# A change to a kernel

A Trainium2 kernel in raw Bass. Each change is traced through the code before it is run; then its result is given, and at the end why.

## The inputs

From the reference program:

~~~python
D_MODEL = 1024
BATCH = 1
SEQ = 1024
DEPTH = 1
DEC_BATCH = 8
DEC_SEQ = 1
PAST_LEN = 4096
PAGE_SIZE = 128
N_GROUPS = 4
W_GRP = D_MODEL // N_GROUPS
HEAD_DIM = 64
H_A = W_GRP // HEAD_DIM
H_C = W_GRP // HEAD_DIM
H_M = 4
HEAD_DIM_M = W_GRP // H_M
G_B = 4
GB_DIM = W_GRP // G_B
CHUNK = 128
QBLK = 128
C_PAIRS = ((128, 1), (512, 4), (2048, 16))
C_WIN = 2048
N_MEM = 256
N_BUCKETS = 32
MAX_DIST = 2048
CONV_W = 3
D_FF = ((8 * D_MODEL // 3 + 127) // 128) * 128
FORGET_BIAS_MEAN = 2.0
EPS = 1e-6
NEG = -1e30
PROJ_WIDTHS = (W_GRP, W_GRP, W_GRP, H_A, W_GRP, W_GRP, W_GRP, W_GRP, W_GRP, W_GRP)
D_IN = sum(PROJ_WIDTHS)
kernel_name = 'hybrid_fox_sgu_dilated_mem_decoder_step'
_drawn_inputs = setup_inputs
def setup_inputs(seed: int = 0) -> dict:
    key = jax.random.key(seed)
    ks = iter(jax.random.split(key, 40))
    def nrm(shape, scale=1.0):
        return scale * jax.random.normal(next(ks), shape, jnp.float32)
    n_pages = PAST_LEN // PAGE_SIZE
    n_used = DEC_BATCH * n_pages
    n_pool = n_used + (n_used + 3) // 4
    cw = min(C_WIN, PAST_LEN)
    page_table = jax.random.permutation(next(ks), n_pool)[:n_used].reshape(DEC_BATCH, n_pages).astype(jnp.int32)
    return {
        'x_prompt': nrm((BATCH, SEQ, D_MODEL)),
        'x_sample': nrm((DEC_BATCH, DEC_SEQ, D_MODEL)),
        'mem_prompt': nrm((BATCH, N_MEM, D_MODEL)),
        'cache_a_k': nrm((DEPTH, n_pool, PAGE_SIZE, H_A, HEAD_DIM)),
        'cache_a_v': nrm((DEPTH, n_pool, PAGE_SIZE, H_A, HEAD_DIM)),
        'cache_a_logf': jax.nn.log_sigmoid(FORGET_BIAS_MEAN + nrm((DEPTH, n_pool, PAGE_SIZE, H_A))),
        'cache_c_k': nrm((DEPTH, DEC_BATCH, cw, H_C, HEAD_DIM)),
        'cache_c_v': nrm((DEPTH, DEC_BATCH, cw, H_C, HEAD_DIM)),
        'cache_mem_k': nrm((DEPTH, DEC_BATCH, N_MEM, H_M, HEAD_DIM_M)),
        'cache_mem_v': nrm((DEPTH, DEC_BATCH, N_MEM, H_M, HEAD_DIM_M)),
        'state_ffn_conv': nrm((DEPTH, DEC_BATCH, CONV_W - 1, 2 * D_FF)),
        'page_table': page_table,
        'norm_mix': 1.0 + nrm((DEPTH, D_MODEL), 0.02),
        'w_in': nrm((DEPTH, D_MODEL, D_IN), D_MODEL ** -0.5),
        'b_forget': FORGET_BIAS_MEAN + nrm((DEPTH, H_A), 0.5),
        'qk_gain': 1.0 + nrm((DEPTH, 6, HEAD_DIM), 0.02),
        'w_spatial': nrm((DEPTH, G_B, CHUNK, CHUNK), CHUNK ** -0.5),
        'b_spatial': 1.0 + nrm((DEPTH, G_B, CHUNK), 0.1),
        'rel_bias': nrm((N_BUCKETS, H_C), 0.1),
        'norm_mem': 1.0 + nrm((DEPTH, D_MODEL), 0.02),
        'w_mem_kv': nrm((DEPTH, D_MODEL, 2 * W_GRP), D_MODEL ** -0.5),
        'norm_out': 1.0 + nrm((DEPTH, D_MODEL), 0.02),
        'w_out': nrm((DEPTH, D_MODEL, D_MODEL), D_MODEL ** -0.5),
        'norm_ffn': 1.0 + nrm((DEPTH, D_MODEL), 0.02),
        'w_up': nrm((DEPTH, D_MODEL, 2 * D_FF), D_MODEL ** -0.5),
        'conv_w': nrm((DEPTH, CONV_W, 2 * D_FF), CONV_W ** -0.5),
        'conv_b': nrm((DEPTH, 2 * D_FF), 0.02),
        'w_down': nrm((DEPTH, D_FF, D_MODEL), D_FF ** -0.5),
    }
def setup_inputs(seed=0):
    import zlib
    import numpy as np
    out = dict(_drawn_inputs(seed))
    spreads = {}
    factors = {'norm_mix': 2.825,
     'norm_mem': 2.837,
     'norm_out': 3.573,
     'norm_ffn': 2.936,
     'conv_b': 5.106}
    for name, (base, spread) in spreads.items():
        noise = np.random.default_rng([zlib.crc32(name.encode()), seed]).standard_normal(out[name].shape)
        drawn = base * np.exp(spread * noise) if base else spread * noise
        out[name] = jnp.asarray(drawn.astype(out[name].dtype))
    for name, factor in factors.items():
        out[name] = (out[name] * factor).astype(out[name].dtype)
    return out
~~~

## The kernel

This version passes the check below. Parts that the changes do not touch are left out, as marked.

~~~python
import math
import numpy as np
import concourse.bass as bass
from concourse import mybir
from concourse.alu_op_type import AluOpType as ALU
from contextlib import ExitStack
P = 128
DM, SEQ, NSAMP, NMEM = 1024, 1024, 8, 256
COLS = NSAMP + SEQ
KC = DM // P
NT = SEQ // P
WG, HD, NH = 256, 64, 4
DFF = 2816
FT = DFF // P
# ... lines 15 to 21 left out
BLK = [(0, 512), (512, 260), (772, 512), (1284, 512), (1796, 512)]
# ... lines 23 to 72 left out
def build(nc, t):
# ... lines 74 to 78 left out
    with ctx:
# ... lines 80 to 187 left out
        XP = {0: 0, 3: 1, 4: 2, 1: 3, 5: 4, 6: 5, 2: 6, 7: 7}
# ... lines 189 to 209 left out
        upr.append(at("upr1", [P, 7, 512], f32, o6 - 14336)[0])
# ... lines 211 to 224 left out
        HK = FT // 2
# ... lines 226 to 231 left out
        w_a = [at(f"wa{k}", [P, 512], f32, wa_off[k])[0] for k in range(HK)]
        w_b = [at(f"wb{k}", [P, 512], f32, set1 + 2048 * k)[0] for k in range(HK)]
        bh, bl, wh, wl, wr = [], [], [], [], []
        for n, o5 in enumerate((set0, set0 + 8256, set0 + 16512, spare)):
            h_, o6 = at(f"bh{n}", [P, H2], f32r, o5)
            bh.append(h_)
            h_, o6 = at(f"bl{n}", [P, H2], f32r, o6)
            bl.append(h_)
            h_, o6 = at(f"wh{n}", [P, 512], f32r, o6)
            wh.append(h_)
            wr.append(at(f"wr{n}", [P, 512], f32, o6)[0])
            h_, o6 = at(f"wl{n}", [P, 512], f32r, o6)
            wl.append(h_)
        xq0, o6 = at("xq0", [P, 4, H2], f32, A1 + 2 * 4128)
        assert o6 == A2
        xq1, o6 = at("xq1", [P, 4, H2], f32, conv0)
        xq2, o6 = at("xq2", [P, 4, H2], f32, o6)
# ... lines 249 to 276 left out
        def S(name):
            if name not in sems:
                sems[name] = ctx.enter_context(nc.semaphore(name))
            return sems[name]
# ... lines 281 to 288 left out
        WID = [w for _, w in BLK] + [512]
# ... lines 290 to 307 left out
        TOK = [(t["mem"][0:P], P, 9), (t["mem"][P:2 * P], P, 10), (t["x_sample"], NSAMP, 0)] + \
# ... lines 309 to 325 left out
        def chunk_turns():
            turns = {u: [] for u in range(-1, NU)}
            for b in range(1, 5):
                for kc in range(KC):
                    turns[UI[(b - 1, kc if kc < 4 else 7)]].append(POS[b] * KC + kc)
# ... lines 331 to 342 left out
        for u_ in range(NU):
            acc_ += k_room[u_]
            while n_ < NKP and acc_ * NKP >= (n_ + 1) * sum(k_room.values()) * 0.999:
                K_AT[u_].append(n_)
# ... lines 347 to 349 left out
        K_ASK = {u: [n + 4 for n in K_AT.get(u - 1, ()) if n + 4 < NKP] for u in range(NU)}
# ... lines 351 to 355 left out
        def load_pages(sp, pool, seq, group, slot, pages=range(4), dst=ring, sem="ring_ld"):
# ... lines 357 to 361 left out
        def ck_rows(cache, c, b0):
            if c == 0:
                v = cache[0, b0:b0 + 4, 1920:2048]
            elif c == 1:
# ... lines 366 to 370 left out
        cm = [(DIL, c, b0) for b0 in (0, 4) for c in range(3)] + [(MEMG, c, b0) for b0 in (0, 4) for c in range(2)]
        NCM = len(cm)
        def cm_load(sp, dst, i, sem, key):
            g, c, b0 = cm[i]
            if g == DIL:
                src = ck_rows(t["cache_c_" + key], c, b0)
                n = CROWS[c]
            else:
                src = t["cache_mem_" + key][0, b0:b0 + 4, c * P:(c + 1) * P].rearrange("b r h e -> r b (h e)")
                n = P
            sp.dma_start(dst[0:n], src).then_inc(sem, 16)
        HEADS = [(ATT, hh) for hh in range(NH)] + [(MEMG, 0), (MEMG, 2)] + [(DIL, hh) for hh in range(NH)]
        PAIR = [0, 0, 1, 1, 2, 3, 4, 4, 5, 5]
        PAIR_GROUP = [ATT, ATT, MEMG, MEMG, DIL, DIL]
        STEPS = len(HEADS) * NT
        VCOL = [slice(0, HD + 1), slice(HD + 1, 2 * HD + 2)]
        DORD = [4, 5, 6, 7, 0, 1, 2, 3]
        S3_, S1_, S2_, S4_, A11_, A12_, A22_ = range(7)
        PROD = [("P1", 0)]
        for p in range(FT):
            PROD += [("P5", p), ("P6", p), ("P2", p), ("P7", p)] + ([("P1", p + 1)] if p + 1 < FT else []) \
                + [("P4", p), ("P3", p)]
        p_no = {x: n + 1 for n, x in enumerate(PROD)}
        NPROD = len(PROD)
        slotX, slotY, slotW, slotF = [0], [1], [2], [3]
        for p in range(FT):
            slotX.append(slotF[p]); slotY.append(slotW[p]); slotW.append(slotX[p]); slotF.append(slotY[p])
        PHASE = ["P1", "P2", "P6", "P7", "P4", "P5", "P3"]
        NSTEP = len(PHASE) * HK
        def step_of(phase, k):
            return PHASE.index(phase) * HK + k
        def col_half(c):
            return slice(0, H2) if c == 0 else slice(H2, COLS)
        def operand(st):
            ph, k = PHASE[st // HK], st % HK
            f = k if ph in ("P1", "P6", "P7", "P5") else HK + k
# ... lines 407 to 424 stand in the diff
            SUM_BEFORE[step_of("P5", k_) - 2].append(("T1", k_))
            SUM_BEFORE[step_of("P3", k_) - 1].append(("S4", k_))
        SUM_BEHIND[26].append(("x12", 0))
# ... lines 428 to 435 stand in the diff
        def xq(mi, ni):
            return scr_x2[4 * mi:4 * mi + 4, :, col_half(ni)].rearrange("d p c -> p d c")
        OUT_AT = {"P2": (xq0, 0, 0), "P6": (xq1, 0, 1), "P7": (xq2, 1, 1), "P4": (xq0, 1, 0), "P5": (xq2, 1, 1), "P3": (xq1, 0, 1)}
        XT = [7, 6, 5, 4, 3, 2, 1, 0, "S"]
        SX = {0: 0, 2: 1, 3: 2, 1: 3}
        qdil = oN[:, :, WG:2 * WG]
        OCOL = {ATT: 0, DIL: WG, MEMG: 3 * WG}
        ALTERNATE = [7, 0, 6, 1, 5, 2, 4, 3]
        ALTERNATE_0 = [6, 0, 7, 1, 5, 2, 4, 3]
        PREP_TWO = {0: "k0", 2: "k1", 4: "q1", 6: "q0"}
        PREP_MEM = {0: "k0", 2: "q0", 6: "q1"}
        def two(H):
            return HEADS[H][0] != MEMG
        def prep_piece(H, s):
            if H + 1 >= len(HEADS):
                return None
            return (PREP_TWO if two(H + 1) else PREP_MEM).get(s)
        def gcol(H, r0):
            return ssx[r0:r0 + HD, 11 + HEADS[H][0]:12 + HEADS[H][0]]
        def nblk(g):
            return qtile(g) + 1 if two(g // NT) else 4
        def qtile(g):
            H, s = divmod(g, NT)
            return s if not two(H) else ALTERNATE_0[s] if H == 0 else ALTERNATE[s] if H + 1 < len(HEADS) else NT - 1 - s
        big_to = [0]
        for g_ in range(STEPS):
            big_to.append(big_to[-1] + (nblk(g_) > 4))
        FIRST = {"k0": 4, "k1": 5, "q1": 6, "q0": 7}
        prep_list = [(H, p) for H in range(len(HEADS)) for p in ((PREP_TWO if two(H) else PREP_MEM).values() if H else FIRST)]
        PN = {k: i + 1 for i, k in enumerate(prep_list)}
        def pbank(H, piece):
            return FIRST[piece] if H == 0 else 7 if (H, piece) == (1, "k0") else 3
        NVA = NSAMP * PAGES // 4
        NV = NVA + NCM
        def vset(k):
            if k < NVA:
# ... lines 472 to 481 left out
        for k_ in range(32, NVA):
            v_step[k_] = max(v_step[k_], M0 + 6)
        V_AT = {}
        for k_, g_ in enumerate(v_step):
            V_AT.setdefault(g_, []).append(k_)
# ... lines 487 to 494 left out
        H2_ORDER = [f for k_ in range(HK) for f in ((k_, HK + k_) if k_ >= 4 else (HK + k_,))]
# ... lines 496 to 498 left out
        def wb_total(k):
            return 16 * len(range(k % 4, 3 + NT, 4)) + 16 * (k // 4 + 1)
# ... lines 501 to 503 left out
        for k_ in range(NV):
            if vset(k_)[2]:
                SET_END[v_step[k_]] = SET_END.get(v_step[k_], []) + [(vset(k_)[0], k_)]
# ... lines 507 to 513 left out
        def _(sp):
            sp.dma_start(prm_a[:, :], t["prm"][:, 0:PR["gain"][1]]).then_inc(S("prm_ld"), 16)
            def w_load(q):
                b, kc = divmod(q, KC)
                b -= 1
                src = t["w_in"][0, kc * P:(kc + 1) * P, BLK[b][0]:BLK[b][0] + WID[b]] if b >= 0 else \
# ... lines 520 to 522 left out
                sp.dma_start(wst[:, q % 4, 0:WID[b]], src).then_inc(S(f"stage_ld{q % 4}"), 16)
# ... lines 524 to 540 left out
            def tok_load(i):
                src, n, _ = TOK[i]
# ... lines 543 to 546 left out
                sp.dma_start(tok[i % 4][0:n], src).then_inc(S(f"tok_ld{i % 4}"), 16)
# ... lines 548 to 585 left out
            def v_load(hp):
# ... lines 587 to 589 left out
                src = (o_va, o_vc, o_mv)[grp][:, c:c + 2 * HD].rearrange("(t p) e -> p t e", p=P)
                sp.dma_start(vst[:, par, 0:nk, 1:1 + 2 * HD], src).then_inc(S(f"v_ld{par}"), 16)
# ... lines 592 to 599 left out
            def toe_load(dst, row, sem):
                r = row + 3 if row else 0
                src = scr_r[r:r + 1, 0:SEQ]
                sp.dma_start(dst, bass.AP(src.tensor, src.offset, [[1, P], [1, SEQ]])).then_inc(S(sem), 16)
# ... lines 604 to 759 left out
                x2_store(d)
                if d == KC - 1:
                    sp.wait_ge(S("mv_lo"), 12)
                    sums_load(1)
                    plain_load(1)
                if 4 <= d + 3 < KC:
                    sp.wait_ge(S("wo_split"), d + 2)
                    sp.dma_start(wost(d + 3)[:, :, :], t["w_outL"][DORD[d + 3]]).then_inc(S(f"wgt_ld{(d + 3) % 2}"), 16)
            sp.wait_ge(S("stat"), KC + 1)
            sp.dma_start(scr_rs[0:KC * P].rearrange("(p c) -> p c", p=P), rstd_bc[:, 0:KC]).then_inc(S("pre_ld"), 16)
            sp.dma_start(scr_rs[KC * P:COLS].rearrange("(p c) -> p c", c=1), rstd_bc[P - NSAMP:P, KC:KC + 1]).then_inc(S("pre_ld"), 16)
            sp.wait_ge(S("pre_ld"), 80)
            sp.dma_start(rstd_bc[:, :], bass.AP(scr_rs.tensor, scr_rs.offset, [[0, P], [1, COLS]])).then_inc(S("mid_ld"), 16)
            def act_store(p):
                sp.wait_ge(S("gated"), p + 1)
                if p:
                    sp.wait_ge(S("act_st"), 16 * p)
                sp.dma_start(scr_act[p], va[:, :]).then_inc(S("act_st"), 16)
            def act_load(f, full=False):
                sp.wait_ge(S("act_st"), 16 * (f + 1))
                if f >= 4:
                    sp.wait_ge(S(f"stage_ld{f % 4}"), act_total(f - 4))
                c = slice(0, COLS if full else H2)
                sp.dma_start(act_t[f][:, c], scr_act[f, :, c]).then_inc(S(f"stage_ld{f % 4}"), 16)
            def act_load2(f):
                i = H2_ORDER.index(f)
                if i >= 4:
                    sp.wait_ge(S(f"x_ld{i % 4}"), h2_total(i - 4))
                if i == 0:
                    sp.wait_ge(S("act_st"), 16 * (FT - 1))
                if f == FT - 1:
                    sp.wait_ge(S("act_st"), 16 * FT)
                sp.dma_start(act_t[f][:, col_half(1)], scr_act[f, :, col_half(1)]).then_inc(S(f"x_ld{i % 4}"), 16)
            def down_w(mi, f):
                return dnL[f, :, 512 * mi:512 * mi + 512]
            def wa_load(k):
# ... lines 796 to 805 stand in the diff
                n = RING_NO[st]
                sp.wait_ge(S("p_done"), NPROD + st - 3)
                sp.dma_start(wr[st % 4][:, :], down_w(mi, HK + k)).then_inc(S(f"ring_ld{n % 4}"), 16)
            def x_quarter(i, dst, mi, ni):
                if i:
                    sp.wait_ge(S("y_ld"), 16 * i)
                sp.dma_start(dst[:, :, :], xq(mi, ni)).then_inc(S("y_ld"), 16)
            def y_store(ph, j):
                buf, mi, ni = OUT_AT[ph]
                sp.wait_ge(S("x2_add"), KC + 4 * EVICT.index(ph) + j + 1)
                sp.dma_start(t["o_yT"][:, 4 * mi + j, col_half(ni)], buf[:, j, :]).then_inc(S("y_out"), 16)
            for c in range(FT):
                if c + 2 < FT:
                    sp.wait_ge(S("p_done"), p_no["P7", c])
                    sums_load(c + 2)
                if c == 1:
                    sp.wait_ge(S("x2_st"), 16 * KC)
                if c:
                    act_store(c - 1)
                if c + 2 < FT:
                    sp.wait_ge(S("p_done"), p_no["P4", c])
                    plain_load(c + 2)
                if c == FT - 2:
                    sp.wait_ge(S("p_done"), p_no["P1", FT - 1])
                    for f in range(4):
                        act_load(f, True)
                    sp.wait_ge(S("p_done"), p_no["P5", FT - 1])
                    for k in range(8):
                        wa_load(k)
            sp.wait_ge(S("p_done"), p_no["P2", FT - 1])
            for f in range(4, 8):
                act_load(f)
            sp.wait_ge(S("p_done"), p_no["P7", FT - 1])
            for f in range(8, 16):
                act_load(f)
            sp.wait_ge(S("p_done"), p_no["P3", FT - 1])
            for k in range(8, HK):
                wa_load(k)
            for f in range(16, 21):
                act_load(f)
            for f in H2_ORDER[0:7]:
                act_load2(f)
# ... lines 848 to 855 stand in the diff
            x_quarter(0, xq0, 0, 0)
            for st in range(HK, NSTEP):
# ... lines 858 to 869 stand in the diff
                if st == step_of("P6", 6):
                    sp.wait_ge(S("y_out"), 16 * 4)
                    x_quarter(3, xq0, 1, 0)
                if st == step_of("P5", 0):
                    for j in range(4):
                        y_store("P4", j)
                if st == step_of("P3", 3):
                    for j in range(4):
                        y_store("P5", j)
            for j in range(3):
                y_store("P3", j)
            for ch in range(2):
                sp.wait_ge(S("x2_add"), KC + 24 + ch)
                c0 = H2 + ch * HC
                sp.dma_start(t["o_yT"][:, 3, c0:c0 + HC], xq1[:, 3, ch * HC:(ch + 1) * HC]).then_inc(S("y_out"), 16)
            sp.wait_ge(S("out"), 48)
            sp.wait_ge(S("y_out"), 16 * 17)
        class PassTargets:
            def __init__(self, eng):
                self.eng, self.cur = eng, {}
            def wait(self, name, c):
                if c > self.cur.get(name, 0):
                    self.cur[name] = c
                    self.eng.wait_ge(S(name), c)
        def zview(k):
            return ps[0:rows(k), bank[k], :]
        def wait_zo_free(e, k):
            n = prompt_no[k]
            if n >= 4:
                m = [x for x in prompt_no if prompt_no[x] == n - 4][0]
                if m[0] == 2:
                    e.wait_ge(S("ob_ready"), m[1] + 1)
                done = sum(n_out[x[0]] for x in prompt_no if prompt_no[x] % 4 == n % 4 and prompt_no[x] < n and x[0] != 2)
                if done:
                    e.wait_ge(S(f"zo_out{n % 4}"), 16 * done)
        SBANK = lambda a: ps[:, 2 * a:2 * a + 2, :].rearrange("p b c -> p (b c)")
# ... lines 906 to 919 left out
        def _(pe):
# ... lines 921 to 965 left out
            def prep(H, piece):
                hp, i = PAIR[H], int(piece[1])
                src = (qst if piece[0] == "q" else kst)[:, hp % 2]
                bank_ = pbank(H, piece)
                if hp == 0:
                    src = qst0 if piece[0] == "q" else kst0
# ... lines 972 to 974 left out
                elif H > 0:
                    T_.wait("p_lo", PN[(H, piece)] - 1)
                nb = 2 if piece == "k0" and not two(H) else 4
                for j in range(nb):
                    m = pe.transpose(ps[:, bank_, j * P:(j + 1) * P], src[:, 4 * i + j, :], ident)
# ... lines 980 to 1026 left out
            def side_by_side(group):
                b = group[0][0]
                for kc in range(KC):
# ... lines 1030 to 1032 left out
                    for k in group:
# ... lines 1034 to 1042 left out
                        elif kc == KC - 1:
# ... lines 1044 to 1051 left out
            for u, k in enumerate(units):
# ... lines 1053 to 1068 left out
                for kc in range(KC):
# ... lines 1070 to 1082 left out
                    elif kc == KC - 1:
# ... lines 1084 to 1154 left out
            def turn(x):
# ... lines 1156 to 1167 left out
                for j in range(KC):
                    src = oS[:, j // 2, (j % 2) * P:(j % 2 + 1) * P] if tt == "S" else oN[:, tt, j * P:(j + 1) * P]
                    m = pe.transpose(OBANK(x, r)[:, j // 4, j % 4, :], src, ident[0:r, 0:r])
                m.then_inc(S("ot_pe"), 1)
            for g in range(STEPS + 3):
# ... lines 1173 to 1182 left out
                mine = V_AT.get(g, ())
# ... lines 1184 to 1284 left out
            T3 = lambda i: (hhi[:, i, half2], hlo[:, i, half2])
            B22 = lambda i: (hhi[:, 4 + i, half1], hlo[:, 4 + i, half1])
            T4 = lambda i: (hhi[:, 4 + i, half2], hlo[:, 4 + i, half2])
            def p1(p):
                pe.wait_ge(S("st_lo"), 3 * p + 1)
# ... lines 1290 to 1293 left out
                seven("P1", p, slotX[p], A11_, B11, True, (7,) * 4 if p == 0 else None)
            p1(0)
            for p in range(FT):
                f0 = p == 0
                pe.wait_ge(S("st_lo"), 3 * p + 2)
                if p:
                    pe.wait_ge(S("c_sum"), 5 * (p - 1) + 1)
                seven("P5", p, slotY[p], S1_, T1, True, (8,) * 4 if f0 else None)
                pe.wait_ge(S("st_lo"), 3 * p + 3)
                pe.wait_ge(S("copied"), 3 * p + 1)
                seven("P6", p, slotX[p], S2_, V, False, (9, 10, 12, 13) if f0 else None)
# ... lines 1305 to 1308 left out
                seven("P2", p, slotW[p], A12_, B21, True, (14, 14, 14, 15) if f0 else None)
# ... lines 1310 to 1316 left out
                seven("P7", p, slotX[p], S3_, T3, False)
# ... lines 1318 to 1320 left out
                seven("P4", p, slotX[p], A22_, T4, False, (11, 16, 19, 21) if f0 else None)
                pe.wait_ge(S("c_sum"), 5 * p + 2)
                seven("P3", p, slotY[p], S4_, B22, False)
            bank_of = [slotF[FT - 1], slotW[FT - 1], slotX[FT - 1], slotY[FT - 1]]
            def bank_free(ph, j):
                if ph == "P1":
                    pe.wait_ge(S("c_sum"), 5 * (FT - 1) + (-1, 1, 3, 4)[j])
                    return
                if ph == "P2":
                    pe.wait_ge(S("copied"), 3 * FT + j + 1)
                    return
                pe.wait_ge(S("x2_add"), KC + 4 * (PHASE.index(ph) - 2) + j + 1)
            FRESH = ("P1", "P6", "P5")
            for st in range(NSTEP):
                ph, k = PHASE[st // HK], st % HK
                n = st % 4
                pe.wait_ge(S("mv_lo"), MV0 + st + 1)
                pe.wait_ge(S("st_lo"), ST0 + st + 1)
                fresh = ph in FRESH
                for j in range(4):
# ... lines 1341 to 1343 left out
                    for ch in range(2):
# ... lines 1345 to 1347 left out
                        m = pe.matmul(out, lo_, bh[n][:, cs], start=False, stop=(k == HK - 1), skip_group_check=not fresh)
                        if k == HK - 1 and (j < 3 and ch == 1 or j == 3 and ch == 0 and st == NSTEP - 1):
# ... lines 1350 to 1352 left out
        def _(act):
# ... lines 1354 to 1365 left out
            def tok_square(i):
                _, n, c = TOK[i]
                act.wait_ge(S(f"tok_ld{i % 4}"), 16 * (i // 4 + 1))
# ... lines 1369 to 1406 left out
            def evict(u, k):
# ... lines 1408 to 1418 left out
                if b in COPY or b == 2:
                    if tt != "S":
                        wait_zo_free(act, k)
                    elif b == 1:
# ... lines 1423 to 1459 left out
            for u, k in enumerate(units[0:NU - 1]):
                evict(u, k)
# ... lines 1462 to 1568 left out
            evict(NU - 1, units[NU - 1])
            for g in range(STEPS + 4):
                for n, k in SET_END.get(g - 1, ()):
# ... lines 1572 to 1629 left out
            def scale_x2(d):
# ... lines 1631 to 1633 left out
                src = x2[:, XP[kc], :]
                act.activation(hgl[:, 0:COLS] if d == KC - 1 else src, src, ACT.Copy, scale=gain[:, 3, kc:kc + 1])\
                    .then_inc(S("hg"), 1)
            def x_high(dst, src):
                act.activation(dst, src, ACT.Copy).then_inc(S("mv_hi"), 1)
# ... lines 1639 to 1693 left out
            def u2_copy(c):
                act.wait_ge(S("p_done"), p_no["P6", c])
# ... lines 1696 to 1698 left out
            def u3_copy(c):
                act.wait_ge(S("p_done"), p_no["P7", c])
                copy_out(ug[:, half2], slotX[c])
            act.wait_ge(S("p_done"), p_no["P1", 0])
# ... lines 1703 to 1722 left out
            act.wait_ge(S("ms_pe"), 1)
            act.activation(rstd_bc[:, 0:KC + 1], ps[:, 6, 0:KC + 1], ACT.Sqrt, scale=1.0 / DM, bias=epsc[:, 0:1]).then_inc(S("ms_cp"), 1)
            u3_copy(0)
            w_vec(1)
            def tails(u, ft):
                act.activation(u10[:, ft, 0:2].unsqueeze(1), u[:, COLS - 2:COLS].unsqueeze(1), ACT.Copy)
                act.activation(u10[:, ft, 2:10].unsqueeze(1), u[:, 0:NSAMP].unsqueeze(1), ACT.Copy)
            def affine(dst, u, ft):
                act.activation(dst[:, NSAMP:COLS], u[:, NSAMP:COLS], ACT.Identity, scale=conv[:, 2, ft:ft + 1],
                               bias=conv[:, 3, ft:ft + 1]).then_inc(S("aff"), 1)
            def affine_g(p):
                act.wait_ge(S("c_sum"), 5 * p + 3)
                if p:
                    act.wait_ge(S("gated"), p)
                tails(ug, FT + p)
                affine(vg, ug, FT + p)
            def affine_a(p):
                act.wait_ge(S("c_sum"), 5 * p + 5)
                if p:
                    act.wait_ge(S("act_st"), 16 * p)
                tails(ua, p)
                affine(va, ua, p)
            def silu(p):
                act.wait_ge(S("tap"), 6 * p + 4)
                act.activation(vg[:, :], vg[:, :], ACT.Silu).then_inc(S("silu"), 1)
            def b_hi(st):
                ph, k = PHASE[st // HK], st % HK
                if st < 3:
                    act.wait_ge(S("p_done"), p_no["P3", FT - 2])
                elif st > 3:
                    act.wait_ge(S("p_done"), NPROD + st - 3)
                if ph in ("P1", "P2"):
                    f = k + (HK if ph == "P2" else 0)
                    act.wait_ge(S(f"stage_ld{f % 4}"), act_total(f))
                elif ph != "P7" and ph != "P3":
                    act.wait_ge(S("s_vec"), VEC_NO[{"P6": "T2", "P4": "T4", "P5": "T1"}[ph], k])
# ... lines 1759 to 1767 stand in the diff
                    act.wait_ge(S("s_vec"), VEC_NO["S1", k])
                act.activation(wh[st % 4][:, :], weight(st), ACT.Copy).then_inc(S("st_hi"), 1)
            def p1_copy(j):
                act.wait_ge(S("pair_done"), j + 1) if j < 3 else act.wait_ge(S("p_done"), NPROD + HK)
                b0 = 2 * (slotF, slotW, slotX, slotY)[j][FT - 1]
                act.activation(u_p1[:, j, :].rearrange("p (b c) -> p b c", b=2), ps[:, b0:b0 + 2, 0:HC], ACT.Copy)\
                    .then_inc(S("copied"), 1)
            for c in range(FT):
                more = c + 1 < FT
                if c:
                    if more:
                        w_plain(c + 1)
                    else:
                        b_hi(0)
                    affine_a(c - 1)
                    if more:
                        w_sums(c + 1)
                    else:
                        b_hi(1)
                    u2_copy(c)
                    if more:
                        w_vec(c + 1)
                    else:
                        w_hi(0)
                        w_hi(1)
                    silu(c - 1)
                    if not more:
                        b_hi(2)
                        w_hi(2)
                    u3_copy(c)
                if more:
                    act.wait_ge(S("p_done"), p_no["P1", c + 1])
                    act.wait_ge(S("c_sum"), 5 * c + 1)
                    copy_out(p1c[:, :], slotX[c + 1])
                affine_g(c)
            b_hi(3)
            w_hi(3)
# ... lines 1805 to 1815 stand in the diff
            def link(ins):
                chain[0] += 1
                ins.then_inc(S("dve_chain"), 1)
                dve.wait_ge(S("dve_chain"), chain[0])
            dve.memset(ssx[:, :], 1.0).then_inc(S("dve_set"), 1)
            dve.memset(fa[:, :], 0.0).then_inc(S("dve_set"), 1)
            dve.memset(epsc[:, :], EPS).then_inc(S("dve_set"), 1)
            dve.memset(lmask[:, :], 1.0).then_inc(S("dve_set"), 1)
            dve.wait_ge(S("dve_set"), 4)
            dve.memset(lmask[:, ::PAGES], 0.0).then_inc(S("dve_set"), 1)
            def tables():
                for s in (0, 2, 4):
                    link(dve.tensor_scalar(gq[:, s, :], gq[:, s, :], QSCALE, None, ALU.mult))
                dve.wait_ge(S("tab_ld"), 48)
                for j in range(3):
                    w = min(512, NR - 512 * j)
                    dve.wait_ge(S("rt_pe"), (1, 2, 6)[j])
                    dve.tensor_tensor(rtab[:, 512 * j:512 * j + w], ps[0:NH, (4, 7, 5)[j], 0:w], rtab[:, 512 * j:512 * j + w],
                                      ALU.add).then_inc(S("rtab"), 1)
                for c in range(3):
                    n = CROWS[c]
                    m = dve.tensor_scalar(bsamp[0:n, c, :], ps[0:n, 5, 256 + NH * c:256 + NH * c + NH],
                                          cv("lm")[0:n, c:c + 1], None, ALU.add)
                m.then_inc(S("rtab"), 1)
            dve.wait_ge(S("prm_ld"), 16)
            def split_lo(q):
                dve.wait_ge(S("w_hi"), q + 1)
                w = WAT[q // KC]
                dve.tensor_tensor(wlo[:, wslot(q), 0:w], wst[:, q % 4, 0:w], whi[:, wslot(q), 0:w].bitcast(f32),
                                  ALU.subtract).then_inc(S("w_split"), 1)
            def x_lo(i):
                dve.wait_ge(S("x_hi"), i + 1)
                c, w, kc, g = xwhere(i)
                dve.scalar_tensor_tensor(out=hlo[:, kc, c], in0=xslot(i), scalar=gain[:, g, kc:kc + 1],
                                         in1=hhi[:, kc, c].bitcast(f32), op0=ALU.mult, op1=ALU.subtract)\
                    .then_inc(S("x_split"), 1)
# ... lines 1852 to 2386 left out
            def x_low(dst, src, hi_, high=None):
                lows[0] += 1
                dve.wait_ge(S("mv_hi"), high or lows[0])
                dve.tensor_tensor(dst, src, hi_.bitcast(f32), ALU.subtract).then_inc(S("mv_lo"), 1)
# ... lines 2391 to 2411 left out
            def w_low(p, n, a, b):
                dve.wait_ge(S("st_hi"), 3 * p + n)
                dve.wait_ge(S("s_vec"), 2 * p + 2)
                dve.tensor_tensor(upl[p % 2][:, a:b, :], upr[p % 2][:, a:b, :], uph[p % 2][:, a:b, :].bitcast(f32), ALU.subtract).then_inc(S("st_lo"), 1)
# ... lines 2416 to 2477 left out
            def c11(p):
                dve.wait_ge(S("p_done"), p_no["P2", p])
# ... lines 2480 to 2494 left out
            def c21(p):
                dve.wait_ge(S("p_done"), p_no["P4", p])
                dve.scalar_tensor_tensor(out=c2(ug[:, half1]), in0=slot2(slotX[p]), scalar=-1.0, in1=c2(rstd_bc[:, half1]),
                                         op0=ALU.mult, op1=ALU.mult).then_inc(S("c_sum"), 1)
            def c12(p):
                dve.wait_ge(S("p_done"), p_no["P3", p])
# ... lines 2501 to 2520 left out
                dve.tensor_tensor(bl[st % 4][:, :], operand(st), bh[st % 4][:, :].bitcast(f32), ALU.subtract).then_inc(S("mv_lo"), 1)
            def w_lo(st):
                ph, k = PHASE[st // HK], st % HK
                dve.wait_ge(S("st_hi"), ST0 + st + 1)
                dve.tensor_tensor(wl[st % 4][:, :], weight(st), wh[st % 4][:, :].bitcast(f32), ALU.subtract).then_inc(S("st_lo"), 1)
            def ring_landed(st):
                n = RING_NO[st]
                dve.wait_ge(S(f"ring_ld{n % 4}"), ring_total(n))
                return wr[st % 4][:, :]
            def made(name, k):
                dve.wait_ge(S("s_vec"), VEC_NO[name, k])
            def summed(out, a, b, op):
                dve.tensor_tensor(out, a, b, op).then_inc(S("s_vec"), 1)
            def down_sum(name, k):
                top1, top2 = act_t[k][:, col_half(0)], act_t[k][:, col_half(1)]
                bot1, bot2 = act_t[HK + k][:, col_half(0)], act_t[HK + k][:, col_half(1)]
                wa, wb = w_a[k][:, :], w_b[k][:, :]
                if name == "T3":
                    if k >= 4:
                        i = H2_ORDER.index(k)
                        dve.wait_ge(S(f"x_ld{i % 4}"), h2_total(i))
                    else:
                        dve.wait_ge(S(f"stage_ld{k % 4}"), act_total(k))
                    i = H2_ORDER.index(HK + k)
                    dve.wait_ge(S(f"x_ld{i % 4}"), h2_total(i))
                    summed(top2, bot2, top2, ALU.subtract)
                if name == "T2":
                    made("T3", k)
                    dve.wait_ge(S("mv_lo"), MV0 + step_of("P1", k) + 1)
                    summed(top1, top1, top2, ALU.add)
                if name == "T4":
                    made("T2", k)
                    dve.wait_ge(S("mv_lo"), MV0 + step_of("P2", k) + 1)
                    summed(bot1, bot1, top1, ALU.subtract)
                if name == "T1":
                    made("T4", k)
# ... lines 2557 to 2563 stand in the diff
                    made("S3", k)
                    raw = ring_landed(step_of("P6", k))
                    summed(raw, raw, wa, ALU.subtract)
                if name == "S1":
                    made("S3", k)
                    raw = ring_landed(step_of("P4", k))
                    summed(wb, wb, raw, ALU.add)
                if name == "S2b":
                    dve.wait_ge(S("st_lo"), ST0 + step_of("P7", k) + 1)
                    summed(wa, wr[step_of("P4", k) % 4][:, :], wa, ALU.subtract)
                if name == "S4":
                    made("S2b", k)
                    raw = ring_landed(step_of("P3", k))
                    summed(raw, raw, wa, ALU.subtract)
                if name in ("x12", "x22", "x21"):
                    i, buf = {"x12": (2, xq1), "x22": (3, xq2), "x21": (4, xq0)}[name]
                    dve.wait_ge(S("y_ld"), 16 * i)
                    dve.wait_ge(S("copied"), 3 * FT + 4)
                    summed(buf[:, :, :], buf[:, :, :], u_p1[:, :, :], ALU.add)
            def evict(ph, j):
                e = EVICT.index(ph)
                end = (PHASE.index(ph) + 1) * HK
                dve.wait_ge(S("pair_done"), 3 * (e + 1) + j + 1) if j < 3 else dve.wait_ge(S("p_done"), NPROD + end)
                buf = OUT_AT[ph][0]
                if j == 0:
                    if ph == "P2":
                        dve.wait_ge(S("y_ld"), 16)
                    elif ph != "P5" and ph != "P3":
                        made({"P6": "x12", "P7": "x22", "P4": "x21"}[ph], 0)
                b0 = 2 * (slotF, slotW, slotX, slotY)[j][FT - 1]
                if ph == "P3" and j == 3:
                    dve.wait_ge(S("pair_done"), 3 * 7 + 1)
                    for ch in range(2):
                        if ch == 1:
                            dve.wait_ge(S("p_done"), NPROD + end)
                        q = buf[:, j, ch * HC:(ch + 1) * HC]
                        dve.tensor_tensor(q, ps[:, b0 + ch, 0:HC], q, ALU.add).then_inc(S("x2_add"), 1)
                    return
                q = c2(buf[:, j, :])
                dve.tensor_tensor(q, ps[:, b0:b0 + 2, 0:HC], q, ALU.add).then_inc(S("x2_add"), 1)
# ... lines 2604 to 2619 left out
                    taps(c - 1, ug, vg, FT + c - 1, 1)
                if more:
                    w_low(c + 1, 1, A11_, A22_ + 1)
                else:
                    b_lo(0)
                if c:
                    taps(c - 1, ua, va, c - 1, 2)
                c11(c)
                if c:
                    gated(c - 1)
                else:
                    dve.wait_ge(S("ms_cp"), 1)
                    dve.reciprocal(rstd_bc[:, 0:KC + 1], rstd_bc[:, 0:KC + 1]).then_inc(S("stat"), 1)
                if more:
                    w_low(c + 1, 2, S3_, S1_ + 1)
                else:
                    b_lo(1)
                c22(c)
                if c:
                    c22_scale(c)
                if more:
                    w_low(c + 1, 3, S2_, S4_ + 1)
                else:
                    w_lo(0)
                    w_lo(1)
                    b_lo(2)
                    w_lo(2)
                if c == 0:
                    c22_scale(c)
                c21(c)
                sample_g(c)
            c12(FT - 1)
            sample_a(FT - 1)
            b_lo(3)
            w_lo(3)
            taps(FT - 1, ug, vg, 2 * FT - 1, 1)
# ... lines 2656 to 2673 stand in the diff
        def _(pool):
            pool.memset(nhalf[:, :], -0.5).then_inc(S("pool_chain"), 1)
            chain = [1]
            def inverse_rms(out, src, width, done, value):
                r = src.shape[0]
                n = src.shape[1]
                pool.tensor_scalar(out, src, 1.0 / width, EPS, ALU.mult, ALU.add).then_inc(S("pool_chain"), 1)
                chain[0] += 1
                pool.wait_ge(S("pool_chain"), chain[0])
                pool.tensor_tensor(out, out, nhalf[0:r, 0:n], ALU.pow).then_inc(S(done), 1)
            pool.wait_ge(S("ca_ld"), 48)
            for i in range(2):
                pool.indirect_dma_start(out=lfp[:, i, :], out_offset=None, in_=lfpool,
                                        in_offset=bass.IndirectOffsetOnAxis(ap=pidx[:, i:i + 1], axis=0))\
                    .then_inc(S("lfp_ld"), 16)
            pool.wait_ge(S("x_sq"), 2)
            inverse_rms(rsx[:, 9:11], ssx[:, 9:11], DM, "rs_row", 1)
            def v_load(k):
                if k >= 4:
                    pool.wait_ge(S("v_used"), k - 3)
                if k < NVA:
                    pool.indirect_dma_start(out=vring[:, k % 4].rearrange("p r c -> p (r c)"), out_offset=None, in_=vrows,
                                            in_offset=bass.IndirectOffsetOnAxis(ap=gtab[:, 0, k:k + 1], axis=0))\
                        .then_inc(S(f"vr_ld{k % 4}"), 16)
                else:
                    cm_load(pool, vring[:, k % 4], k - NVA, S(f"vr_ld{k % 4}"), "v")
            for u, k in enumerate(units):
                if k == (0, "S"):
                    pool.wait_ge(S("x_sq"), 6)
                    inverse_rms(rsx[:, 0:4], ssx[:, 0:4], DM, "rs_row", 2)
                if k == (0, 3):
                    pool.wait_ge(S("x_sq"), len(TOK))
                    inverse_rms(rsx[:, 4:9], ssx[:, 4:9], DM, "rs_row", 3)
                    pool.wait_ge(S("const_ld"), 48)
                    pool.affine_select(out=wsT[:, :, :], in_=wsT[:, :, :], compare_op=ALU.is_ge, fill=0.0, base=0,
                                       pattern=[[0, NH], [1, P]], channel_multiplier=-1).then_inc(S("ws_mask"), 2)
# ... lines 2710 to 2815 left out
~~~

## The check

Each version is built for the chip and then run in the instruction-level simulator with its race detector on. The run must end, and the outputs must be finite and agree with the reference within bounds. A version can fail by a data race, a semaphore race, a deadlock, NaN or inf, wrong values, a read of memory that it has not written, or a refusal by the build. The simulator fills memory that was never written with NaN and refuses most reads of bytes that still belong to an earlier tile.

## Change 1, to the kernel above

~~~diff
--- before.py
+++ after.py
@@ -407,18 +407,18 @@
             return act_t[f][:, col_half(1 if ph in ("P7", "P3") else 0)]
         def weight(st):
             ph, k = PHASE[st // HK], st % HK
-            return (w_a[k] if ph in ("P1", "P7") else w_b[k] if ph == "P5" else wr[st % 4])[:, :]
+            return (w_a[k] if ph in ("P1", "P7") else w_b[k] if ph in ("P2", "P5") else wr[st % 4])[:, :]
         RING_NO = {}
-        for ph_ in ("P1", "P2", "P6", "P4", "P3"):
+        for ph_ in ("P1", "P6", "P4", "P3"):
             for k_ in range(HK):
                 RING_NO[step_of(ph_, k_)] = len(RING_NO)
         SUM_BEFORE = {st: [] for st in range(NSTEP)}
         SUM_BETWEEN = {st: [] for st in range(NSTEP)}
         SUM_BEHIND = {st: [] for st in range(NSTEP)}
         for k_ in range(HK):
-            SUM_BEFORE[5 + k_ if k_ < 6 else 2 * k_ - 1].append(("T3", k_))
-            SUM_BEHIND[5 + k_ if k_ < 6 else 2 * k_ - 1].append(("T2", k_))
-            SUM_BEHIND[13 + k_].append(("S3", k_))
+            SUM_BEFORE[6 + k_ if k_ < 5 else 2 * k_ + 1].append(("T3", k_))
+            SUM_BEHIND[6 + k_ if k_ < 5 else 2 * k_ + 1].append(("T2", k_))
+            SUM_BEHIND[14 + k_].append(("S3", k_))
             SUM_BEFORE[step_of("P6", k_) - 1].append(("S2", k_))
             SUM_BEFORE[step_of("P7", k_)].append(("T4", k_))
             SUM_BETWEEN[step_of("P4", k_)] += [("S1", k_), ("S2b", k_)]
@@ -428,8 +428,10 @@
         SUM_BEHIND[34].append(("x22", 0))
         SUM_BEHIND[38].append(("x21", 0))
         VEC_NO = {}
+        EVICT_AT = {step_of(ph_, HK - 1) + 2: ph_ for ph_ in PHASE[1:-1]}
         for st_ in range(NSTEP):
-            for x_ in SUM_BEFORE[st_] + SUM_BETWEEN[st_] + SUM_BEHIND[st_]:
+            first_, second_ = (SUM_BETWEEN, SUM_BEFORE) if st_ in EVICT_AT else (SUM_BEFORE, SUM_BETWEEN)
+            for x_ in first_[st_] + second_[st_] + SUM_BEHIND[st_]:
                 VEC_NO[x_] = 2 * FT + len(VEC_NO) + 1
         MV0, ST0 = 21, 3 * FT
         EVICT = ["P2", "P6", "P7", "P4", "P5", "P3"]
@@ -796,10 +798,13 @@
                 if k >= 4:
                     sp.wait_ge(S(f"ring_ld{k % 4}"), ring_total(k - 4))
                 sp.dma_start(w_a[k][:, :], down_w(0, k)).then_inc(S(f"ring_ld{k % 4}"), 16)
-            def wb_load(k):
-                if k >= 4:
-                    sp.wait_ge(S(f"tok_ld{k % 4}"), wb_total(k - 4))
-                sp.dma_start(w_b[k][:, :], down_w(1, k)).then_inc(S(f"tok_ld{k % 4}"), 16)
+            def wb_load(n):
+                if n >= 4:
+                    sp.wait_ge(S(f"tok_ld{n % 4}"), wb_total(n - 4))
+                if n >= HK:
+                    sp.wait_ge(S("st_lo"), ST0 + step_of("P2", n - HK) + 1)
+                src = down_w(0, HK + n) if n < HK else down_w(1, n - HK)
+                sp.dma_start(w_b[n % HK][:, :], src).then_inc(S(f"tok_ld{n % 4}"), 16)
             def ring_load(st):
                 ph, k = PHASE[st // HK], st % HK
                 mi = 1 if ph in ("P6", "P4") else 0
@@ -848,8 +853,10 @@
             act_store(FT - 1)
             sp.wait_ge(S("aff"), 2 * FT)
             sp.dma_start(t["o_u10"], u10[:, :, :]).then_inc(S("out"), 16)
-            for f in H2_ORDER[7:-1]:
-                act_load2(f)
+            for k in range(HK):
+                wb_load(k)
+                if k < 10:
+                    act_load2(H2_ORDER[7 + k])
             sp.wait_ge(S("act_st"), 16 * FT)
             act_load(21)
             act_load2(21)
@@ -858,12 +865,12 @@
                 ph, k = PHASE[st // HK], st % HK
                 if st in RING_NO:
                     ring_load(st)
-                if ph == "P2":
-                    if k == 1:
-                        x_quarter(1, xq1, 0, 1)
-                    if k == 3:
-                        x_quarter(2, xq2, 1, 1)
-                    wb_load(k)
+                if ph == "P2" and k == 1:
+                    x_quarter(1, xq1, 0, 1)
+                if ph == "P2" and k == 3:
+                    x_quarter(2, xq2, 1, 1)
+                if HK < st <= 2 * HK:
+                    wb_load(st - 1)
                 if st == step_of("P6", 3):
                     for j in range(4):
                         y_store("P2", j)
@@ -1759,9 +1766,11 @@
                 act.activation(bh[st % 4][:, :], operand(st), ACT.Copy).then_inc(S("mv_hi"), 1)
             def w_hi(st):
                 ph, k = PHASE[st // HK], st % HK
-                if ph in ("P1", "P2", "P4"):
+                if ph in ("P1", "P4"):
                     n = RING_NO[st]
                     act.wait_ge(S(f"ring_ld{n % 4}"), ring_total(n))
+                elif ph == "P2":
+                    act.wait_ge(S(f"tok_ld{k % 4}"), wb_total(k))
                 elif ph in ("P6", "P3"):
                     act.wait_ge(S("s_vec"), VEC_NO["S2" if ph == "P6" else "S4", k])
                 elif ph == "P5":
@@ -1805,11 +1814,14 @@
             affine_a(FT - 1)
             silu(FT - 1)
             for st in range(4, NSTEP):
+                if st == HK + 1:
+                    p1_copy(0)
+                    p1_copy(1)
                 b_hi(st)
+                if st == HK + 1:
+                    p1_copy(2)
+                    p1_copy(3)
                 w_hi(st)
-                if st == HK + 2:
-                    for j in range(4):
-                        p1_copy(j)
         @block.vector
         def _(dve):
             chain = [0]
@@ -2557,7 +2569,7 @@
                     dve.wait_ge(S("mv_lo"), MV0 + step_of("P6", k) + 1)
                     summed(top1, bot2, top1, ALU.subtract)
                 if name == "S3":
-                    dve.wait_ge(S(f"tok_ld{k % 4}"), wb_total(k))
+                    dve.wait_ge(S(f"tok_ld{(HK + k) % 4}"), wb_total(HK + k))
                     dve.wait_ge(S("st_lo"), ST0 + step_of("P1", k) + 1)
                     summed(wa, wa, wb, ALU.subtract)
                 if name == "S2":
@@ -2656,18 +2668,25 @@
             taps(FT - 1, ua, va, FT - 1, 2)
             gated(FT - 1)
             for st in range(4, NSTEP):
-                for name, k in SUM_BEFORE[st]:
-                    down_sum(name, k)
+                ph = EVICT_AT.get(st)
+                if ph:
+                    evict(ph, 0)
+                    evict(ph, 1)
+                else:
+                    for name, k in SUM_BEFORE[st]:
+                        down_sum(name, k)
                 b_lo(st)
+                if ph:
+                    evict(ph, 2)
+                    evict(ph, 3)
                 for name, k in SUM_BETWEEN[st]:
                     down_sum(name, k)
                 w_lo(st)
+                if ph:
+                    for name, k in SUM_BEFORE[st]:
+                        down_sum(name, k)
                 for name, k in SUM_BEHIND[st]:
                     down_sum(name, k)
-                ph = PHASE[(st - 3) // HK]
-                if (st - 3) % HK == HK - 1 and ph in EVICT:
-                    for j in range(4):
-                        evict(ph, j)
             for j in range(4):
                 evict("P3", j)
         @block.gpsimd
~~~

### Trace

1. The diff by hunk, with HK=11 and steps P1 0-10, P2 11-21, P6 22-32, P7 33-43, P4 44-54, P5 55-65, P3 66-76.
 - `weight`, `RING_NO`: P2 weights move from `wr` to `w_b`. The T3/T2/S3 steps shift.
 - `EVICT_AT` = {23:P2, 34:P6, 45:P7, 56:P4, 67:P5}. `VEC_NO` lists SUM_BETWEEN ahead of SUM_BEFORE at those steps.
 - `wb_load(n)` runs n 0..21 on `tok_ld{n%4}`, slot `w_b[n%11]`.
 - SP: loads 0..10 go before the step loop, interleaved with `act_load2`; loads 11..21 at st 12..22. The `x_quarter` calls stay at st 12 and 14.
 - `w_hi`: P2 waits `tok_ld`. `p1_copy` moves to st 12.
 - S3's wait becomes `wb_total(HK+k)`. DVE evictions move to the start of the `EVICT_AT` steps, and SUM_BEFORE moves behind `w_lo` there.

2. Is set1 free when `wb_load(0)` is issued? Previously the first load followed `ring_load(11)`, behind p_done NPROD+8. Now SP has passed `sp.wait_ge(S("p_done"), p_no["P3", FT-1])`, `gated` FT and `aff` 2·FT. `b_hi(0..2)` write set0 after P3 of FT-2 (even), so set1 appears to serve the odd p, the last being 21. PE is its last reader, and P3 of 21 closes it. The declarations behind set1 are left out, but `w_b` keeps its size: 11 × 2048 from set1.

3. Semaphore counts. `wb_total(k)` = 16·len(range(k%4, 11, 4)) + 16·(k//4+1). For n=0: 48+16=64. For n=11: sem 3, 32+16·3=80, the third load there (3, 7, 11). For n=21: sem 1, 48+96=144, the sixth (1, 5, ..., 21). Each load n>=4 waits for n-4, so no two in-flight DMAs share a semaphore. `w_hi` for P2 uses k = n 0..10; S3 uses HK+k. They agree.

4. Is `w_b[k]` overwritten too soon? `wb_load(11+k)` waits `st_lo` ST0+11+k+1, which is `w_lo(11+k)` completing. That waits `st_hi`, so ACT's read is over too. PE reads only `wh`/`wl`. Closed by the added wait.

5. Are `wr`/`wl` safe? `o6` is not advanced after `wr`, so `wl[n]` lies on `wr[n]`. A P2 `w_lo(st)` writes `wl[st%4]` behind `b_hi(st)`'s wait p_done NPROD+st-3, so step st-4 is finished. `ring_load(22)` writes slot 2, last used by step 18, and waits NPROD+19: exact.

 Ring numbers: P6 k=0 is n=11, P4 22, P3 33. Prior user n-4: 7 (step 7), 18 (step 29), 29 (step 51). All precede the p_done waits, so landings do not mix. `ring_total`'s body is left out; it is called by n only.

6. Can SP and DVE lock at the P2/P6 edge? SP st 22: `ring_load(22)` first (step 18 done), then `wb_load(21)` waits `w_lo(21)`. DVE step 21 needs S2,0, hence ring 22, already issued. S2,1 in DVE step 22 needs ring 23, issued after `w_lo(21)`. No cycle. S3,k at DVE step 14+k needs load 11+k, whose wait is DVE step 11+k; the last is step 24 against 21. S2,k at 21+k follows S3,k at 14+k.

7. T3/T2 steps: k=0 at 6, 4 at 10, 5 at 11, 10 at 21. T3 k=4 needs H2_ORDER positions 4 and 5, loaded before the store. H2_ORDER has 4+14=18 entries; `7+k`, k<10, covers 7..16 as the slice `[7:-1]` did, and entry 17 is f=21. T2,10 behind step 21 precedes `b_hi(32)`, which waits for it, and so all T3 are done before P7 reads `top2`.

8. Evictions. At DVE 23, `evict("P2",0)` waits pair_done 4, set in PE step 21, whose operands DVE step 21 produced. `evict(...,3)` waits p_done NPROD+22, step 21 again. PE step 22 waits x2_add KC+j+1, which these supply; its operands came at DVE 22. For P6 at 34, x12 came behind step 26; for P7 at 45, x22 behind 34; for P4 at 56, x21 behind 38; P5 at 67 needs none. The x2_add order P2, P6, P7, P4, P5, P3 is unchanged. PSUM reads follow pair_done per slot, and PE re-enters a slot only after x2_add.

9. Deferred SUM_BEFORE: step 23 S2,2 (used at 24), 34 T4,1 (used at 45), 56 T1,3 (used at 58), 67 S4,2 (used at 68). Does any same-step `w_lo` need them? Step 23 uses S2,1, step 67 S4,1; both earlier. `w_hi(24)` waits S2,2 after ACT has done `w_hi(23)`, so DVE's `w_lo(23)` can finish. `VEC_NO` lists BETWEEN, BEFORE, BEHIND at those steps, matching the DVE loop.

10. y_store P2 at SP 25 waits evictions at DVE 23; before it, rings up to 25 are issued, and DVE 23 needs S2,2 = ring 24. Store P5 at 69 waits DVE 67, needing ring 68. P4 at 55 waits DVE 56, which needs no ring. No lock.

11. `p1_copy` at ACT 12: copies 0-2 wait pair_done 1-3 and copy 3 p_done NPROD+11, all PE step 10, whose inputs are complete at ACT/DVE 10. PE step 11 waits `copied` and gets it. No cycle, and the reads follow each slot's last matmul.

12. Lost waits. `ring_load(12)` used to put p_done NPROD+9 ahead of `x_quarter(1, xq1)`. The buffer starts at `conv0`. ACT's conv reads end with `aff` 2·FT; DVE's taps and sample work precede `gated` FT in its FIFO queue; both were waited by SP. `x_quarter(0)` has not moved, and act_st 16·FT still precedes all of them.

13. A subtler loss: `w_hi(11)` formerly followed a ring load issued after SP's act_st 16·FT wait; `wb_load(0)` precedes it. So ACT's `p1_copy` into `u_p1` no longer inherits SP's act_st 16·FT wait, which covered the final `va` store. Does `u_p1` share bytes with `va`? Its declaration is left out. `xq0` covers A1+8256 to A2, and that load still follows act_st. Nothing printed shows an overlap, so it stays a reservation only.

14. Weighing: the riskiest new access is the early fill and refill of `w_b`; the fill is closed by p_done of P3 FT-1, the refill by `st_lo` of the matching P2 step. Counts, vector numbering and evictions agree. No fault stands in printed lines, so a pass is forecast, with the `u_p1` placement as the remaining risk, which would be a data race.

Verdict before the run: it passes the check (chance of passing: 83 in 100).

### Result

The version passed the check. It also gave the right result on a Trainium2 chip.

## Why change 1 passed

A near version deadlocked:

~~~text
DeadlockException: Deadlock detected!
simulate(): machine quiescent with 7 timeline(s) still parked — deadlock:
  Core 0: DVE waits for SP, SP waits for DVE.
  Core 0: DVE is stuck at I-20199 (TensorTensor, kernel.py:2545): ring_ld3 (Sem137) is 1088 and must be >= 1104. SP I-3546 (DMACopy, kernel.py:813) would add 16, but comes 1 instruction after I-3544, where SP is stuck; 8 more instructions would add to it.
  Core 0: SP is stuck at I-3544 (DMACopy, kernel.py:807): st_lo (Sem186) is 87 and must be >= 88. DVE I-20206 (TensorTensor, kernel.py:2537) would add 1, but comes 4 instructions after I-20199, where DVE is stuck; 55 more instructions would add to it.
[cut]
~~~

From that version to this one:

~~~diff
--- before.py
+++ after.py
@@ -866,10 +866,10 @@
                 if st in RING_NO:
                     ring_load(st)
-                if ph == "P2":
-                    if k == 1:
-                        x_quarter(1, xq1, 0, 1)
-                    if k == 3:
-                        x_quarter(2, xq2, 1, 1)
-                    wb_load(HK + k)
+                if ph == "P2" and k == 1:
+                    x_quarter(1, xq1, 0, 1)
+                if ph == "P2" and k == 3:
+                    x_quarter(2, xq2, 1, 1)
+                if HK < st <= 2 * HK:
+                    wb_load(st - 1)
                 if st == step_of("P6", 3):
                     for j in range(4):
~~~

The tight place is the P2/P6 edge on the SP queue, which issues in order. Refilling a `w_b` slot needs `sp.wait_ge(S("st_lo"), ST0 + step_of("P2", n - HK) + 1)`. For n = 21 that is 66 + 21 + 1 = 88, the increment of DVE's `w_lo(21)`. Before it, DVE step 21 runs `SUM_BEFORE`, which holds S2,0; its `ring_landed(step_of("P6", 0))` needs ring load 11, on `ring_ld3`, issued at SP step 22.

The near version called `wb_load(HK + k)` in P2's own step, so n = 21 fell at step 21, ahead of `ring_load(22)`. Its message fits. SP I-3544 is stuck with `st_lo` at 87, needing 88. DVE I-20199 waits for `ring_ld3`, which SP I-3546, one instruction later, would raise. `st_lo`'s increment, I-20206, comes four instructions after I-20199.

The passing lines, `if HK < st <= 2 * HK:` with `wb_load(st - 1)`, move each refill one step later. Load 21 now falls at step 22, where `ring_load(22)` stands first in the loop body and waits only for p_done NPROD+19, PE step 18. S2,0 gets its weights, `w_lo(21)` runs, and SP goes on. The rule comes from the code and the message: an SP wait must not stand before a load that its own signaller needs before it can signal.

The trace in hindsight. The forecast was right. Step 6 decided it: it placed `ring_load(22)` ahead of `wb_load(21)` and found S2,0 in DVE step 21 served, which is exactly the cycle of the near version. 

Step 2 inferred from `b_hi(0..2)` and parity that set1 serves the odd p, with the declarations left out. Step 5 took `ring_total` unseen. Step 13 left open whether `u_p1` shares bytes with `va`. The simulator run reported no race or read of another tile's bytes in any of these places, and the chip's result was right; the addresses themselves remain unprinted.

To carry over. When loads with a reuse wait are added to an in-order DMA issue queue, check for each wait whether the engine that must signal it first needs a load standing later on that queue, above all at the last trip before the next phase.
